# A change to a kernel

A Trainium2 kernel in Tile. Each change is traced through the code before it is run; then its result is given, and at the end why.

## The inputs

From the reference program:

~~~python
D_MODEL = 1024
BATCH = 1
SEQ = 256
DEPTH = 2
D_MIX = D_MODEL
D_RG = D_MIX // 2
RG_BLOCKS = 8
RG_BLOCK_W = D_RG // RG_BLOCKS
CONV_W = 4
RG_C = 8.0
GLA_HEADS = 4
GLA_VD = D_MIX - D_RG
GLA_KD = GLA_VD // 2
GLA_DK = GLA_KD // GLA_HEADS
GLA_DV = GLA_VD // GLA_HEADS
GLA_RANK = 16
GLA_TAU = 16.0
GLA_CHUNK = 64
D_IN = 2 * D_RG + 2 * GLA_KD + 2 * GLA_VD + GLA_RANK
D_FF = 2816
N_EXPERTS = 8
TOP_K = 2
N_DENSE = (DEPTH + 1) // 2
N_MOE = DEPTH // 2
EPS = 1e-6
kernel_name = "hybrid_rglru_gla_moe_adaln_trunk"
_drawn_inputs = setup_inputs
def setup_inputs(seed: int = 0) -> dict:
    key = jax.random.key(seed)
    ks = jax.random.split(key, 32)
    def nrm(k, shape, scale):
        return scale * jax.random.normal(k, shape, jnp.float32)
    a0 = jax.random.uniform(ks[13], (DEPTH, D_RG), jnp.float32, 0.9, 0.999)
    a_root = a0 ** (1.0 / RG_C)
    rg_lambda = jnp.log(a_root) - jnp.log1p(-a_root)
    return {
        "x": nrm(ks[0], (BATCH, SEQ, D_MODEL), 1.0),
        "c": nrm(ks[1], (BATCH, D_MODEL), 1.0),
        "ada_w": nrm(ks[2], (DEPTH, D_MODEL, 6 * D_MODEL), 0.5 * D_MODEL ** -0.5),
        "ada_b": nrm(ks[3], (DEPTH, 6 * D_MODEL), 0.01),
        "norm_mix_g": 1.0 + nrm(ks[4], (DEPTH, D_MODEL), 0.05),
        "norm_ffn_g": 1.0 + nrm(ks[5], (DEPTH, D_MODEL), 0.05),
        "w_in": nrm(ks[6], (DEPTH, D_MODEL, D_IN), D_MODEL ** -0.5),
        "rg_conv_w": nrm(ks[7], (DEPTH, CONV_W, D_RG), CONV_W ** -0.5),
        "rg_conv_b": nrm(ks[8], (DEPTH, D_RG), 0.01),
        "rg_wa": nrm(ks[9], (DEPTH, RG_BLOCKS, RG_BLOCK_W, RG_BLOCK_W), RG_BLOCK_W ** -0.5),
        "rg_ba": nrm(ks[10], (DEPTH, D_RG), 0.01),
        "rg_wx": nrm(ks[11], (DEPTH, RG_BLOCKS, RG_BLOCK_W, RG_BLOCK_W), RG_BLOCK_W ** -0.5),
        "rg_bx": nrm(ks[12], (DEPTH, D_RG), 0.01),
        "rg_lambda": rg_lambda,
        "gla_wg2": nrm(ks[14], (DEPTH, GLA_RANK, GLA_KD), GLA_RANK ** -0.5),
        "gla_bg": nrm(ks[15], (DEPTH, GLA_KD), 0.1),
        "gla_norm_g": 1.0 + nrm(ks[16], (DEPTH, GLA_DV), 0.05),
        "w_out": nrm(ks[17], (DEPTH, D_MIX, D_MODEL), D_MIX ** -0.5),
        "ffn_w1": nrm(ks[18], (N_DENSE, D_MODEL, D_FF), D_MODEL ** -0.5),
        "ffn_w3": nrm(ks[19], (N_DENSE, D_MODEL, D_FF), D_MODEL ** -0.5),
        "ffn_w2": nrm(ks[20], (N_DENSE, D_FF, D_MODEL), D_FF ** -0.5),
        "router_w": nrm(ks[21], (N_MOE, D_MODEL, N_EXPERTS), D_MODEL ** -0.5),
        "moe_w1": nrm(ks[22], (N_MOE, N_EXPERTS, D_MODEL, D_FF), D_MODEL ** -0.5),
        "moe_w3": nrm(ks[23], (N_MOE, N_EXPERTS, D_MODEL, D_FF), D_MODEL ** -0.5),
        "moe_w2": nrm(ks[24], (N_MOE, N_EXPERTS, D_FF, D_MODEL), D_FF ** -0.5),
        "final_g": 1.0 + nrm(ks[25], (D_MODEL,), 0.05),
    }
def setup_inputs(seed=0):
    import zlib
    import numpy as np
    out = dict(_drawn_inputs(seed))
    spreads = {}
    factors = {'rg_conv_b': 4.403, 'rg_ba': 64.0, 'rg_bx': 44.518, 'gla_bg': 3.915, 'gla_norm_g': 3.926}
    for name, (base, spread) in spreads.items():
        noise = np.random.default_rng([zlib.crc32(name.encode()), seed]).standard_normal(out[name].shape)
        drawn = base * np.exp(spread * noise) if base else spread * noise
        out[name] = __import__('jax').numpy.asarray(drawn.astype(out[name].dtype))
    for name, factor in factors.items():
        out[name] = (out[name] * factor).astype(out[name].dtype)
    return out
~~~

## The kernel

This version passes the check below. Parts that the changes do not touch are left out, as marked.

~~~python
from contextlib import ExitStack
import concourse.bass as bass
import concourse.tile as tile
from concourse import mybir
from concourse._compat import with_exitstack
from concourse.masks import make_identity
F32 = mybir.dt.float32
F32R = mybir.dt.float32r
BF16 = mybir.dt.bfloat16
I32 = mybir.dt.int32
AF = mybir.ActivationFunctionType
ALU = mybir.AluOpType
AX = mybir.AxisListType
PSUM = bass.MemoryType.PSUM
P = 128
H = 64
SEQ, D, DEPTH = 256, 1024, 2
NT = SEQ // P
KD = D // P
DFF = 2816
KF = DFF // P
NE = 8
# ... lines 23 to 30 stand in the diff
X_AT = 0
# ... lines 32 to 40 stand in the diff
    off = 0
    for name, n in (
        ("nmg", 16), ("nfg", 16), ("cT", 8), ("convw", 32), ("convb", 8), ("ba", 8),
        ("bx", 8), ("lam", 8), ("bg", 4), ("glag", 2), ("rw", 64), ("ab", 96),
    ):
        _COLS[name] = (off, n)
        off += n
    return off
NCOLS = _plan_cols()
@with_exitstack
def trunk(
    ctx: ExitStack,
# ... lines 53 to 63 left out
    f1: bass.AP,
    f3: bass.AP,
    f2: bass.AP,
    m1: bass.AP,
    m3: bass.AP,
    m2: bass.AP,
    fg: bass.AP,
    out: bass.AP,
):
    nc = tc.nc
    pe, dve, act, pool = nc.tensor, nc.vector, nc.scalar, nc.gpsimd
# ... lines 75 to 82 stand in the diff
    banks = [front.enter_context(tc.tile_pool(name="psa", bufs=4, space=PSUM))]
    uid = [0]
    def nm(s):
        uid[0] += 1
        return f"{s}{uid[0]}"
    def pa():
        return banks[0].tile([P, 512], F32, tag="a", name=nm("pa"))
    def pb():
        return psb.tile([P, 512], F32, tag="b", name=nm("pb"))
    def pm():
        return psm.tile([P, 512], F32, tag="m", name=nm("pm"))
    def const(shape, dt, name, pl=cst):
        return pl.tile(shape, dt, tag=name, name=name)
    BANKS = (pm, pm, pa, pa)
    pools = [rawp]
    once = []
    last_load = []
    def slot():
        if once:
            pl = once.pop(0)
        else:
            pl = pools.pop(0)
            pools.append(pl)
        if callable(pl):
            return pl()
        return pl.tile([P, 2048], F32, tag="raw", name=nm("raw"))
    def load(ap):
        t = slot()
        last_load[:] = [nc.sync.dma_start(t[:], ap)]
        return t
    def split(src, n=1024):
        hi = splp.tile([P, 1024], F32R, tag="whi", name=nm("whi"))
        lo = splp.tile([P, 1024], F32R, tag="wlo", name=nm("wlo"))
        with ExitStack() as order:
            if holds:
                for i in holds.pop(0):
                    order.enter_context(tc.issue_after(i.ins))
            act.activation(hi[:, :n], src, AF.Copy)
            dve.tensor_tensor(lo[:, :n], src, hi[:, :n].bitcast(F32), op=ALU.subtract)
        return hi, lo
    holds = []
    def hold(*plan):
        holds[:] = [behind for n, *behind in plan for _ in range(n)]
    def mm3(ps, l_hi, l_lo, r_hi, r_lo, first, last):
        pe.matmul(ps, l_hi, r_hi, start=first, stop=False)
        pe.matmul(ps, l_hi, r_lo, start=False, stop=False)
        return pe.matmul(ps, l_lo, r_hi, start=False, stop=last)
    cv = const([P, NCOLS], F32, "cv")
    act.dma_start(cv[:], cols)
    xs = const([P, NT, D], F32, "xs")
# ... lines 133 to 143 left out
    cs = const([P, KD], F32, "cs")
    act.activation(cs[:], col("cT", 0, 8), AF.Silu)
    cact = const([P, KD, 32], F32, "cact", pre)
    dve.tensor_copy(cact[:], cs[:].unsqueeze(2).to_broadcast([P, KD, 32]))
# ... lines 148 to 175 left out
    pool.affine_select(cmf[:], cmf[:], pattern=[[1, P]], compare_op=ALU.is_ge, fill=0.0,
                       base=0, channel_multiplier=-1)
# ... lines 178 to 180 left out
    def transpose(o, i):
        return pe.transpose(o, i, ident[:i.shape[0], :i.shape[0]])
    gate_m = const([P, D], F32, "gate_m", pre)
    gate_f = const([P, D], F32, "gate_f")
# ... lines 185 to 188 left out
    def ada(layer, kind, on_dve=True, bank=pb):
        n = ("sh_m", "sc_m", "gt_m", "sh_f", "sc_f", "gt_f").index(kind)
        is_gate = kind[:2] == "gt"
        acc = pre.tile([P, D], F32, tag="acc", name=nm("acc"))
# ... lines 193 to 200 left out
        if not on_dve:
            ps = bank()
# ... lines 203 to 217 left out
        if is_gate:
# ... lines 219 to 221 left out
            dst = gate_m if kind == "gt_m" else gate_f
# ... lines 223 to 229 left out
        else:
            r = P
            if on_dve:
                r = 64
                ps = pm()
# ... lines 235 to 239 left out
            tp = pm()
            for b in range(4):
                transpose(tp[:, b * P:b * P + r], row[:r, b * P:(b + 1) * P])
            tv = tp[:].rearrange("p (b i h c) -> p c i h b", i=2, h=2, c=32)[:, 0]
# ... lines 244 to 256 left out
        queue.extend([g, 4] for g in slices)
    def left():
        return sum(n for _, n in queue)
# ... lines 260 to 262 left out
        for _ in range(n):
# ... lines 264 to 283 left out
    def norm(kind, layer, h_hi, h_lo, alone=False):
        turned = []
# ... lines 286 to 299 left out
        def modulate():
            a, b = mod["sc_" + kind, layer], mod["sh_" + kind, layer]
            marks = []
            for j in range(4):
                tv = turned[j][:].rearrange("p (k t) -> p k t", k=2)
                h = pre.tile([P, 2, SEQ], F32, tag="h32", name=nm("h32"), bufs=2)
                for kk in range(2):
                    k = 2 * j + kk
                    ai = act.activation(h[:, kk, :], tv[:, kk, :], AF.Identity, bias=b[:, k:k + 1],
                                        scale=a[:, k:k + 1])
                o = slice(2 * j, 2 * j + 2)
                dve.tensor_copy(h_hi[:, o, :], h[:])
                di = dve.tensor_tensor(h_lo[:, o, :], h[:], h_hi[:, o, :].bitcast(F32), op=ALU.subtract)
# ... lines 313 to 322 left out
    def stationary_pair(ps, unit, h_hi, h_lo):
        parts = [split(unit[:, 0:1024]), split(unit[:, 1024:2048])]
        pv = ps.rearrange("p (b t) -> p b t", b=2)
        for b in range(2):
            for k in range(KD):
                hi, lo = parts[k // 4]
# ... lines 329 to 334 left out
    def residual(units, l_hi, l_lo, gate, block, n_fill=0, keep=0):
        acc = [[pb(), pb()], [pa(), pa()]]
        n = 2 * len(units)
        def add(k0, parts, t, c):
            for i, (hi, lo) in enumerate(parts):
                k = k0 + i
                last = mm3(acc[t][c][:], l_hi[:, k, t * P:(t + 1) * P], l_lo[:, k, t * P:(t + 1) * P],
                           hi[:, c * 512:(c + 1) * 512], lo[:, c * 512:(c + 1) * 512], k == 0, k == n - 1)
            return last
# ... lines 344 to 353 left out
        parts = parts_of(len(units) - 2) + parts_of(len(units) - 1)
# ... lines 355 to 363 left out
    def mixer(layer, fills, h_hi, h_lo, after_norm, next_block):
        with (tc.tile_pool(name=f"mix{layer}", bufs=1) as mp,
              tc.tile_pool(name=f"mid{layer}", bufs=1, side="right", reuse_waits="tile") as md):
# ... lines 367 to 465 left out
            tp = pm()
            tv = tp[:].rearrange("p (t b c) -> p t b c", t=2, b=2)
# ... lines 468 to 486 left out
            def natural(u0, dst, func):
                ps = [pa(), pa()]
                for i in range(2):
                    w = load_fill(win[layer, u0 + i], fills[u0 + i])
                    for j in range(2):
                        hi, lo = split(w[:, j * 1024:(j + 1) * 1024])
# ... lines 493 to 501 left out
            vg = cst.tile([P, NT, D], F32, tag="xn", name=nm("vg"))
# ... lines 503 to 521 left out
            for i in range(2):
                ps = pa()
# ... lines 524 to 560 left out
            for b in range(2):
                tp = pm()
                tv = tp[:].rearrange("p (h t) -> p h t", h=2)
# ... lines 564 to 572 left out
    def dense(layer, per_unit, h_hi, h_lo, next_block):
        fill(AT_DENSE)
        with tc.tile_pool(name="ffn", bufs=1) as fp:
            a_hi = fp.tile([P, KF, SEQ], F32R, tag="a_hi", name="a_hi")
            a_lo = fp.tile([P, KF, SEQ], F32R, tag="a_lo", name="a_lo")
            for u in range(11):
                p1, p3 = pa(), pa()
# ... lines 580 to 588 left out
            last = residual([f2[i] for i in range(11)], a_hi, a_lo, gate_f, next_block(), n_fill=1, keep=LATE_ADA)
# ... lines 590 to 592 left out
    def router_set():
        layer = DEPTH - 1
        A, B = mod["sc_f", layer], mod["sh_f", layer]
# ... lines 596 to 605 left out
    def router_block():
        rwa, lb = ready["rwa"], ready["lb"]
        l = const([P, NT, NE], F32, "l")
        xT = cst.tile([P, KD, SEQ], F32, tag="xn", name="xT")
# ... lines 610 to 612 left out
        def block(t, c):
# ... lines 614 to 617 left out
            tp = pm()
            tv = tp[:].rearrange("p (k s) -> p k s", k=4)
# ... lines 620 to 634 left out
    def experts():
        A, B = mod["sc_f", DEPTH - 1], mod["sh_f", DEPTH - 1]
        l, rss = ready["l"], ready["rss"]
        front.close()
        banks[:] = [ctx.enter_context(tc.tile_pool(name=n, bufs=b, space=PSUM, reuse_waits="tile"))
                    for n, b in (("psi", 3), ("pso", 1))]
        ep = ctx.enter_context(tc.tile_pool(name="moe", bufs=1, reuse_waits="tile"))
        def et(shape, name, dt=F32, bufs=1):
            return ep.tile(shape, dt, tag=name, name=nm(name), bufs=bufs)
        more = ctx.enter_context(tc.tile_pool(name="more", bufs=MORE, side="right", reuse_waits="tile"))
        first = ctx.enter_context(ExitStack())
        ahead = first.enter_context(tc.tile_pool(name="ahead", bufs=AHEAD, side="right", reuse_waits="tile"))
        once.extend([ahead] * AHEAD + [more] * MORE + [rawp] * RAW_BUFS)
        once.append(lambda: cst.tile([P, 2048], F32, tag="xn", name=nm("raw")))
        once.append(lambda: et([P, 2048], "big"))
        pools[:] = [more] * MORE + [rawp] * RAW_BUFS
        t_hi, t_lo = et([P, NT, D], "t_hi", F32R), et([P, NT, D], "t_lo", F32R)
        tri8 = et([P, NE, NE], "tri8")
        pool.memset(tri8[:], 1.0)
        pool.affine_select(tri8[:], tri8[:], pattern=[[1, NE], [-1, NE]], compare_op=ALU.is_gt, fill=0.0,
                           base=0, channel_multiplier=0)
        gt_, eq_ = et([P, NT, NE, NE], "gt_"), et([P, NT, NE, NE], "eq_")
        le = l[:].unsqueeze(3).to_broadcast([P, NT, NE, NE])
        lj = l[:].unsqueeze(2).to_broadcast([P, NT, NE, NE])
        dve.tensor_tensor(eq_[:], lj, le, op=ALU.is_equal)
        dve.tensor_tensor(eq_[:], eq_[:], tri8[:].unsqueeze(1).to_broadcast([P, NT, NE, NE]), op=ALU.mult)
        dve.tensor_tensor(gt_[:], lj, le, op=ALU.is_gt)
        dve.tensor_tensor(gt_[:], gt_[:], eq_[:], op=ALU.add)
        rank = et([P, NT, NE], "rank")
        dve.tensor_reduce(rank[:], gt_[:], axis=AX.X, op=ALU.add)
        sel = et([P, NT, NE], "sel")
        dve.tensor_scalar(sel[:], rank[:], 2.0, None, op0=ALU.is_lt)
        selb = et([P, NT, NE], "selb", BF16)
        dve.tensor_copy(selb[:], sel[:])
        mx = et([P, NT], "mx")
        dve.tensor_reduce(mx[:], l[:], axis=AX.X, op=ALU.max)
        gates = et([P, NT, NE], "gates")
        dve.tensor_tensor(gates[:], l[:], mx[:].unsqueeze(2).to_broadcast([P, NT, NE]), op=ALU.subtract)
        expd = act.activation(gates[:], gates[:], AF.Exp)
        dve.tensor_tensor(gates[:], gates[:], sel[:], op=ALU.mult)
        den = et([P, NT], "den")
        dve.tensor_reduce(den[:], gates[:], axis=AX.X, op=ALU.add)
        dve.reciprocal(den[:], den[:])
        dve.tensor_tensor(gates[:], gates[:], den[:].unsqueeze(2).to_broadcast([P, NT, NE]), op=ALU.mult)
        tri, oneb = et([P, P], "tri", BF16), et([P, P], "oneb", BF16)
        pool.memset(tri[:], 1.0)
        pool.affine_select(tri[:], tri[:], pattern=[[1, P]], compare_op=ALU.is_gt, fill=0.0,
                           base=0, channel_multiplier=-1)
        pool.memset(oneb[:], 1.0)
        pp = pm()
# ... lines 685 to 688 left out
        pos = et([P, NT, NE], "pos")
        dve.scalar_tensor_tensor(pos[:], pv, 1.0, sel[:], op0=ALU.add, op1=ALU.mult)
        iota_i = et([P, 2, P], "h32", I32, bufs=2)[:, 0, :]
        pool.iota(iota_i, pattern=[[1, P]], base=1, channel_multiplier=0)
        iota = et([P, P], "iota")
        dve.tensor_copy(iota[:], iota_i)
        def turned(oh, dt):
            tp = pm()
            tv = tp[:, :SEQ].rearrange("p (t s) -> p t s", t=NT)
            for t in range(NT):
                transpose(tv[:, t, :], oh[:, t, :].bitcast(F32))
            o = et([P, NT, P], "oht", dt, bufs=4)
            act.activation(o[:], tv, AF.Copy)
            return o
        idx_i = et([P, NE], "idx_i", I32)
# ... lines 704 to 712 stand in the diff
            o = et([P, NE], name)
            m, eq = placed["m"], placed["eq"]
            dve.tensor_tensor(eq[:], m[:], src.unsqueeze(1).to_broadcast(sq), op=ALU.mult)
            dve.tensor_reduce(o[:], eq[:], axis=AX.X, op=ALU.add)
            return o
        def place():
            cnt_ps = pm()
            for t in range(NT):
                pe.matmul(cnt_ps[:, :NE], oneb[:], selb[:, t, :], start=(t == 0), stop=(t == NT - 1))
            cnt, key = et([P, NE], "cnt"), et([P, NE], "key")
            act.activation(cnt[:], cnt_ps[:, :NE], AF.Copy)
            pool.tensor_scalar(key[:], cnt[:], float(NE), None, op0=ALU.mult)
            pool.tensor_tensor(key[:], key[:], idx[:], op=ALU.subtract)
            pool.memset(key[:, 0:1], 2.0 * SEQ * NE)
            kj, ke = key[:].unsqueeze(1).to_broadcast(sq), key[:].unsqueeze(2).to_broadcast(sq)
            m, eq = (ep.tile(sq, F32, tag=n_, name=nm(n_)) for n_ in ("pm_", "pe_"))
            def summed(v):
                for n_ in (4, 2, 1):
                    pool.tensor_tensor(v[:, :, :n_], v[:, :, :n_], v[:, :, n_:2 * n_], op=ALU.add)
                return v[:, :, 0]
            pool.tensor_tensor(m[:], kj, ke, op=ALU.subtract)
            pool.tensor_scalar(m[:], m[:], 0.0, 1.0, op0=ALU.max, op1=ALU.min)
            rank = summed(m)
            pool.tensor_tensor(eq[:], rank.unsqueeze(1).to_broadcast(sq), idx[:].unsqueeze(2).to_broadcast(sq),
                               op=ALU.subtract)
            pool.tensor_tensor(eq[:], eq[:], eq[:], op=ALU.mult)
            pool.tensor_scalar(eq[:], eq[:], 1.0, -1.0, op0=ALU.min, op1=ALU.mult)
            pool.tensor_scalar(m[:], eq[:], 1.0, None, op0=ALU.add)
            pool.tensor_tensor(eq[:], m[:], idx[:].unsqueeze(1).to_broadcast(sq), op=ALU.mult)
            number_i = et([P, NE], "number_i", I32)
            pool.tensor_copy(number_i[:], summed(eq))
            placed.update(m=m, eq=eq, cnt=cnt, number=number_i)
        def place_rest():
            for name, src in (("pos", pos), ("gates", gates)):
                placed[name] = [by_place(src[:, t, :], f"{name}_p{t}") for t in range(NT)]
            over_f = by_place(placed["cnt"][:], "over_f")
            dve.tensor_tensor(over_f[:], over_f[:], cap[:], op=ALU.is_gt)
            over = et([P, NE + 1], "over", I32)
            dve.tensor_copy(over[:, :NE], over_f[:])
            most = et([P, 1], "most")
            dve.tensor_reduce(most[:], over_f[:], axis=AX.X, op=ALU.max)
            dve.tensor_copy(over[:, NE:], most[:])
            past = et([P, NT, NE], "past")
            for t in range(NT):
                dve.tensor_tensor(past[:, t, :], placed["pos"][t][:], cap[:], op=ALU.subtract)
            placed.update(past=past, over=over)
        def of_place(w_, p, u):
            if p and p not in ids:
                with tc.issue_after(last_load[0].ins):
                    ids[p] = nc.values_load(placed["number"][0:1, p:p + 1], engines=(mybir.EngineType.SP,),
                                            min_val=0, max_val=NE - 1)
# ... lines 764 to 792 stand in the diff
                    dve.tensor_scalar(r32[:], rss[t][:], 32.0, None, op0=ALU.mult)
                    with ExitStack() as order:
                        if t == NT - 1:
                            order.enter_context(tc.issue_after(ready["xT"].ins))
                            order.enter_context(tc.issue_after(ohi.ins))
                        act.activation(t_hi[:, t, :], xs[:, t, :], AF.Copy, scale=r32[:])
# ... lines 799 to 982 stand in the diff
                for i in range(2):
# ... lines 984 to 990 stand in the diff
        def steps(p):
            for c in range(6):
                a = inner(p, c)
                def rest_of(c=c, a=a):
# ... lines 995 to 1001 stand in the diff
                    if c == 5 and not wide_place(p) and (p - WIDE) % 2 and p + 1 < NE:
                        prepare(tuple(range(p + 1, min(p + 3, NE))))
                yield rest_of
            acc = None
# ... lines 1006 to 1011 stand in the diff
                            last_gain()
                yield rest_of
        def all_steps(places):
            for p in places:
                yield from steps(p)
        prepare((0,))
        streams = [all_steps(range(WIDE)), all_steps(range(WIDE, NE))]
        left_over = None
        for i in map(int, TURNS):
            rest_of = next(streams[i])
            if left_over:
                left_over()
            left_over = rest_of
        left_over()
        fgt = aa["fgt"]
        fin = et([P, NT, D], "big")
        def last_norm():
            for t in range(NT):
                for c in range(2):
                    square(t, c)
                rs = rms(t)
# ... lines 1033 to 1101 stand in the diff
        return norm(kind, layer, *hs[kind, layer], alone)
    hs = {}
    put(ada(0, "sh_m", *ON[7]), ada(0, "sc_m", *ON[7]))
    fill(X_AT)
    nc.sync.dma_start(xs[:], x.rearrange("(b p) d -> p b d", p=P))
    block, modulate = fresh("m", 0, True)
    for t in range(NT):
        for c in range(2):
            block(t, c)
    rest()
    modulate()
# ... lines 1113 to 1120 left out
def _layouts(np, a):
# ... lines 1122 to 1125 left out
    def k_units(w, cols):
        w = w.reshape(KD, P, -1, 256)
# ... lines 1128 to 1133 left out
    cols = np.concatenate([
# ... lines 1135 to 1137 left out
        a["router_w"][0].reshape(KD, P, NE).transpose(1, 0, 2).reshape(P, KD * NE),
# ... lines 1139 to 1151 left out
    return {
        "x": f(a["x"].reshape(SEQ, D)),
        "cols": f(cols),
        "ada_w": f(a["ada_w"].reshape(DEPTH, 4, 2, P, 6, D).transpose(0, 4, 1, 3, 2, 5).reshape(DEPTH, 6, 4, P, 2 * D)),
        "ada_b": f(a["ada_b"]),
        "win": np.stack([win_units(w) for w in a["w_in"]]),
        "winf": f(a["w_in"][:, :, 2560:].reshape(DEPTH, KD, P, 16).transpose(0, 2, 1, 3).reshape(DEPTH, P, P)),
# ... lines 1159 to 1165 left out
        "m1": np.stack([moe_units(w) for w in a["moe_w1"][0]]),
        "m3": np.stack([moe_units(w) for w in a["moe_w3"][0]]),
# ... lines 1168 to 1170 left out
def kernel(**inputs):
# ... lines 1172 to 1179 left out
    for name, a in laid.items():
        arrays[f"in_{name}_dram"] = a
        args.append(nc.dram_tensor(f"in_{name}_dram", a.shape, _mybir.dt.from_np(a.dtype), kind="ExternalInput").ap())
    args.append(nc.dram_tensor("out_0_dram", (SEQ, D), F32, kind="ExternalOutput").ap())
# ... lines 1184 to 1187 left out
~~~

## The check

Each version is built for the chip and then run in the instruction-level simulator with its race detector on. The run must end, and the outputs must be finite and agree with the reference within bounds. A version can fail by a data race, a semaphore race, a deadlock, NaN or inf, wrong values, a read of memory that it has not written, or a refusal by the build. The simulator fills memory that was never written with NaN and refuses most reads of bytes that still belong to an earlier tile. Tile gives a tile its slot at its first write; tiles of one tag take their slots in the order in which the code first writes them, while other ready work may be reordered; a deadlock over slots is found when the kernel is built. The race detector takes semaphore waits and drains, with what follows from them, as order. Queue order serves between TensorE's matmuls and transposes, except in the row-tile case below; on another engine it does not order a compute instruction's write after an earlier compute instruction's read, whatever the distance. It also counts as data races, when nothing orders them, two engines on one PSUM bank and 32-partition quadrant, reads included; two matmuls from different row tiles of one tiling mode into one bank and quadrant; and two Pool instructions in which different Q7 cores both read or both write the same 16 partitions, the cores being counted from each operand's start partition. A wait on an engine's compute instruction covers its earlier compute instructions. Most reads of SBUF or PSUM bytes last written under another tensor's name are refused, padding included.

## Change 1, to the kernel above

~~~diff
--- before.py
+++ after.py
@@ -23,8 +23,8 @@
 EPS = 1e-6
 TAU = 16.0
 RAW_BUFS = 6
-MORE = 4
-AHEAD = 3
+MORE = 9
+AHEAD = 2
 SPLIT_BUFS = 5
 HOLD_N = {0: (1, 0, 0, 0, 3), "f": (0,), 1: (2, 0, 0, 0, 2)}
 LATE_ADA = 0
@@ -32,9 +32,9 @@
 AT_DENSE = 4
 ON = ((False,), (False,), (True,), (True,), (True,), (True,), (False,), (False,), (False,), (True,))
 FILLS = ((2, 1, 1, 1, 1, 1, 1, 1, 1, 2), (0, 0, 1, 3, 0, 0, 0, 0, 0, 0))
-HOLD_E = (0, 2, 1, 1, 1)
+GROUPS = ((64, 32), (64, 64), (64, 32), (64,), (64,), (64,), (64,), (32,))
+SLOTS = tuple(sum(g) for g in GROUPS)
 WIDE = 3
-Q = 32
 TURNS = "00000" + "110" * 18 + "10" * 4 + "11111"
 _COLS = {}
 def _plan_cols():
@@ -75,8 +75,8 @@
     cst = ctx.enter_context(tc.tile_pool(name="cst", bufs=1))
     wk = ctx.enter_context(tc.tile_pool(name="wk", bufs=2))
     rawp = ctx.enter_context(tc.tile_pool(name="rawp", bufs=RAW_BUFS))
-    splp = ctx.enter_context(tc.tile_pool(name="splp", bufs=SPLIT_BUFS))
     front = ctx.enter_context(ExitStack())
+    splp = front.enter_context(tc.tile_pool(name="splp", bufs=SPLIT_BUFS))
     pre = front.enter_context(tc.tile_pool(name="pre", bufs=1))
     psb = ctx.enter_context(tc.tile_pool(name="psb", bufs=2, space=PSUM))
     psm = ctx.enter_context(tc.tile_pool(name="psm", bufs=2, space=PSUM))
@@ -704,9 +704,8 @@
         pool.iota(idx_i[:], pattern=[[1, NE]], base=0, channel_multiplier=0)
         idx, cap = et([P, NE], "idx"), et([P, NE], "cap")
         pool.tensor_copy(idx[:], idx_i[:])
-        pool.memset(cap[:, :WIDE], float(P))
-        pool.memset(cap[:, WIDE:NE - 1], float(H))
-        pool.memset(cap[:, NE - 1:], float(Q))
+        for p in range(NE):
+            pool.memset(cap[:, p:p + 1], float(SLOTS[p]))
         sq = [P, NE, NE]
         placed, ids = {}, {}
         def by_place(src, name):
@@ -764,29 +763,21 @@
             return w_[0, u] if p == 0 else w_[bass.ds(ids[p], 1), u].rearrange("o p n -> (o p) n")
         def wide_place(p):
             return p < WIDE
-        def slots(p):
-            return P if wide_place(p) else H if p < NE - 1 else Q
         def gate_of(p, t):
             return (gates[:, t, 0:1] if p == 0 else placed["gates"][t][:, p:p + 1])
+        def one_hot(dst, p, t, lo, n):
+            slot_of = pos[:, t, 0:1] if p == 0 else placed["pos"][t][:, p:p + 1]
+            return dve.tensor_scalar(dst, iota[:, lo:lo + n].unsqueeze(1).to_broadcast([P, dst.shape[1], n]), slot_of,
+                                     None, op0=ALU.is_equal)
         xe = {}
         def prepare(places):
-            oh = et([P, NT, 2, P], "oh", F32R)
-            at = {}
-            for i, p in enumerate(places):
-                n = slots(p)
-                lo_ = i * P + (0 if i else P - n)
-                at[p] = lo_, lo_ + n
+            n = sum(SLOTS[p] for p in places)
+            oh = et([P, NT, P], "oh", F32R)
+            at = 0
+            for p in places:
                 for t in range(NT):
-                    slot_of = pos[:, t, 0:1] if p == 0 else placed["pos"][t][:, p:p + 1]
-                    if wide_place(p):
-                        ohi = dve.tensor_scalar(oh[:, t, i, :], iota[:], slot_of, None, op0=ALU.is_equal)
-                    else:
-                        ohi = dve.tensor_scalar(oh[:, t, i, :].rearrange("p (i s) -> p i s", s=n),
-                                                iota[:, :n].unsqueeze(1).to_broadcast([P, P // n, n]), slot_of, None,
-                                                op0=ALU.is_equal)
-            base, end = at[places[0]][0], at[places[-1]][1]
-            n = end - base
-            marks = []
+                    ohi = one_hot(oh[:, t:t + 1, at:at + SLOTS[p]], p, t, 0, SLOTS[p])
+                at += SLOTS[p]
             if places[0] == 0:
                 for t in range(NT):
                     r32 = et([P, 1], f"r32_{t}")
@@ -799,184 +790,117 @@
                         dve.scalar_tensor_tensor(t_lo[:, t, :], xs[:, t, :], r32[:], t_hi[:, t, :].bitcast(F32),
                                                  op0=ALU.mult, op1=ALU.subtract)
                 place()
-            xs_of = {}
             for p in places:
-                if wide_place(p):
-                    xs_of[p] = et([P, KD, P], "x_hi", F32R), et([P, KD, P], "x_lo", F32R)
-                else:
-                    xs_of[p] = et([P, KD, slots(p)], "x_n", bufs=2), None
+                xe[p] = (et([P, KD, SLOTS[p]], "x_w") if wide_place(p) else et([P, KD, SLOTS[p]], "x_n", bufs=2))
             for k in range(0, KD, 2):
                 gp = pm()
                 gv = gp[:, :2 * n].rearrange("p (k s) -> p k s", k=2)
                 for kk in range(2):
                     for i, src in enumerate((t_hi, t_lo)):
                         for t in range(NT):
-                            pe.matmul(gv[:, kk, :], src[:, t, (k + kk) * P:(k + kk + 1) * P],
-                                      oh[:, t].rearrange("p i s -> p (i s)")[:, base:end],
+                            pe.matmul(gv[:, kk, :], src[:, t, (k + kk) * P:(k + kk + 1) * P], oh[:, t, :n],
                                       start=(i + t == 0), stop=(i + t == NT))
+                at = 0
                 for p in places:
-                    r = slice(at[p][0] - base, at[p][1] - base)
-                    x_hi, x_lo = xs_of[p]
-                    dst = et([P, 2, P], "h32", bufs=2)[:] if wide_place(p) else x_hi[:, k:k + 2, :]
                     for kk in range(2):
-                        ai = act.activation(dst[:, kk, :], gv[:, kk, r], AF.Identity,
-                                            bias=B[:, k + kk:k + kk + 1], scale=A[:, k + kk:k + kk + 1])
-                    if not wide_place(p):
-                        continue
-                    dve.tensor_copy(x_hi[:, k:k + 2, :], dst)
-                    di = dve.tensor_tensor(x_lo[:, k:k + 2, :], dst, x_hi[:, k:k + 2, :].bitcast(F32),
-                                           op=ALU.subtract)
-                    marks.append((ai, di))
-            if places[0] == 0:
-                hold((HOLD_E[0],), (HOLD_E[1], expd, ohi), *((n_, *m) for n_, m in zip(HOLD_E[2:], marks)))
-            for i, p in enumerate(places):
-                xe[p] = (*xs_of[p], turned(oh[:, :, i, :], F32R))
-        aa = {}
-        def turn(p, c, a):
+                        act.activation(xe[p][:, k + kk, :], gv[:, kk, at:at + SLOTS[p]], AF.Identity,
+                                       bias=B[:, k + kk:k + kk + 1], scale=A[:, k + kk:k + kk + 1])
+                    at += SLOTS[p]
+        aa, late = {}, []
+        def groups(p):
+            lo = 0
+            for m in GROUPS[p]:
+                yield lo, m, H // m
+                lo += m
+        def spread(p):
+            aa["oht", p] = []
+            for lo, m, _ in groups(p):
+                oh = et([P, NT, P], "ohs", F32R)
+                for t in range(NT):
+                    one_hot(oh[:, t, :].rearrange("p (i s) -> p i s", s=m), p, t, lo, m)
+                aa["oht", p].append(turned(oh, F32R))
+        def turn(p, c, parts):
             n = 4 if c < 5 else 2
-            tp = pm()
-            tv = tp[:].rearrange("p (b s) -> p b s", b=4)
-            for b in range(n):
-                ti = transpose(tv[:, b, :], a[:, b * P:(b + 1) * P])
             o = slice(4 * c, 4 * c + n)
-            if not aa:
+            if "pool" not in aa:
                 first.close()
-                ap_ = ctx.enter_context(tc.tile_pool(name="inner", bufs=1, side="right", reuse_waits="tile"))
-                aa["pool"] = ap_
-            if c == 0 and wide_place(p):
-                for h in ("a_hi", "a_lo"):
-                    aa[h] = aa["pool"].tile([P, KF, P], F32R, tag=h, name=nm(h))
-            if not wide_place(p):
-                m = slots(p)
-                if c == 0:
-                    aa["a_n"] = et([P, KF, m], "big")
+                aa["pool"] = ctx.enter_context(tc.tile_pool(name="inner", bufs=1, side="right", reuse_waits="tile"))
+            if c == 0:
+                shape = [P, KF, SLOTS[p]]
+                aa["a", p] = (aa["pool"].tile(shape, F32, tag="a_w", name=nm("a_w")) if wide_place(p)
+                              else et(shape, "big"))
+            for (lo, m, js), a in zip(groups(p), parts):
+                dst = aa["a", p][:, o, lo:lo + m]
+                tp = pm()
+                tv = tp[:].rearrange("p (b s) -> p b s", b=4)
+                for b in range(n):
+                    ti = transpose(tv[:, b, :], a[:, b * P:(b + 1) * P])
                 g = wk.tile([P, 4, m], F32, tag="s", name=nm("g"))
-                if m == H:
-                    act.activation(g[:, :n, :], tv[:, :n, :H], AF.Silu)
-                    dve.tensor_tensor(aa["a_n"][:, o, :], g[:, :n, :], tv[:, :n, H:], op=ALU.mult)
-                    return
-                both = wk.tile([P, 4, 2, m], F32, tag="s", name=nm("q"))
-                tq = tv.rearrange("p b (i j s) -> p b i j s", i=2, j=2)
-                act.activation(both[:, :n], tq[:, :n, :, 0, :], AF.Copy)
-                dve.tensor_tensor(both[:, :n], both[:, :n], tq[:, :n, :, 1, :], op=ALU.add)
-                ai = act.activation(g[:, :n, :], both[:, :n, 0, :], AF.Silu)
-                di = dve.tensor_tensor(aa["a_n"][:, o, :], g[:, :n, :], both[:, :n, 1, :], op=ALU.mult)
-                aa["late"] = ti, ai, di
-                return
-            a_hi, a_lo = aa["a_hi"], aa["a_lo"]
-            aa["last"] = act.activation(a_hi[:, o, :], tv[:, :n, :], AF.Copy)
-            dve.tensor_tensor(a_lo[:, o, :], tv[:, :n, :], a_hi[:, o, :].bitcast(F32), op=ALU.subtract)
-        def inner_narrow(p, c):
-            x_n = xe[p][0]
-            m = slots(p)
-            js = H // m
-            ps = pa()
+                if js == 1:
+                    ai = act.activation(g[:, :n, :], tv[:, :n, :H], AF.Silu)
+                    di = dve.tensor_tensor(dst, g[:, :n, :], tv[:, :n, H:], op=ALU.mult)
+                else:
+                    both = wk.tile([P, 4, 2, m], F32, tag="s", name=nm("q"))
+                    tq = tv.rearrange("p b (i j s) -> p b i j s", i=2, j=2)
+                    act.activation(both[:, :n], tq[:, :n, :, 0, :], AF.Copy)
+                    dve.tensor_tensor(both[:, :n], both[:, :n], tq[:, :n, :, 1, :], op=ALU.add)
+                    ai = act.activation(g[:, :n, :], both[:, :n, 0, :], AF.Silu)
+                    di = dve.tensor_tensor(dst, g[:, :n, :], both[:, :n, 1, :], op=ALU.mult)
+                late[:] = ti, ai, di
+        def inner(p, c):
+            pss = [pa() for _ in GROUPS[p]]
             n = 512 if c < 5 else 256
             nk = 4 if c < 5 else KD
             for h in range(KD // nk):
-                w1, w3 = (load(of_place(w_, p, 2 * c + h)) for w_ in (m1, m3))
-                for kk in range(nk):
-                    k = nk * h + kk
-                    for i, w in enumerate((w1, w3)):
-                        r = H * i + m * (k % js)
-                        pe.matmul(ps[r:r + m, :n], x_n[:, k, :], w[:, kk * n:(kk + 1) * n],
-                                  start=(k < js), stop=(k >= KD - js))
-            a = wk.tile([P, 512], F32, tag="s", name=nm("s"))
-            act.activation(a[:, :n], ps[:, :n], AF.Copy)
-            return a
-        def inner(e, c):
-            if not wide_place(e):
-                return inner_narrow(e, c)
-            x_hi, x_lo, _ = xe[e]
-            p1, p3 = pa(), pa()
-            if c < 5:
-                n = 512
-                for h in range(2):
-                    for ps, w_ in ((p1, m1), (p3, m3)):
-                        w = load(of_place(w_, e, 2 * c + h))
-                        for j in range(2):
-                            hi, lo = split(w[:, j * 1024:(j + 1) * 1024])
-                            for kk in range(2):
-                                k = 4 * h + 2 * j + kk
-                                mm3(ps[:], x_hi[:, k, :], x_lo[:, k, :], hi[:, kk * 512:(kk + 1) * 512],
-                                    lo[:, kk * 512:(kk + 1) * 512], k == 0, k == KD - 1)
-            else:
-                n = 256
-                for ps, w_ in ((p1, m1), (p3, m3)):
-                    w = load(of_place(w_, e, 10))
-                    for j in range(2):
-                        hi, lo = split(w[:, j * 1024:(j + 1) * 1024])
-                        for kk in range(4):
-                            k = 4 * j + kk
-                            mm3(ps[:, :n], x_hi[:, k, :], x_lo[:, k, :], hi[:, kk * n:(kk + 1) * n],
-                                lo[:, kk * n:(kk + 1) * n], k == 0, k == KD - 1)
-            a = wk.tile([P, 512], F32, tag="s", name=nm("s"))
-            act.activation(a[:, :n], p1[:, :n], AF.Silu)
-            dve.tensor_tensor(a[:, :n], a[:, :n], p3[:, :n], op=ALU.mult)
-            return a
-        def outer(e, units, acc):
-            if not wide_place(e):
-                m = slots(e)
-                js = H // m
-                acc = acc or banks[1].tile([P, 512], F32, tag="o", name=nm("po"))
-                for u in units:
-                    w = load(of_place(m2, e, u))
+                ws = [load(of_place(w_, p, 2 * c + h)) for w_ in (m1, m3)]
+                for kk in range(0, nk, 2):
+                    for (lo, m, js), ps in zip(groups(p), pss):
+                        for k1 in (kk, kk + 1):
+                            k = nk * h + k1
+                            for i, w in enumerate(ws):
+                                r = H * i + m * (k % js)
+                                pe.matmul(ps[r:r + m, :n], xe[p][:, k, lo:lo + m], w[:, k1 * n:(k1 + 1) * n],
+                                          start=(k < js), stop=(k >= KD - js))
+            parts = []
+            for ps in pss:
+                a = wk.tile([P, 512], F32, tag="sw" if wide_place(p) else "s", name=nm("s"))
+                act.activation(a[:, :n], ps[:, :n], AF.Copy)
+                parts.append(a)
+            return parts
+        def outer(p, units, accs):
+            accs = accs or ([pb() for _ in GROUPS[p]] if wide_place(p)
+                            else [banks[1].tile([P, 512], F32, tag="o", name=nm("po"))])
+            for u in units:
+                w = load(of_place(m2, p, u))
+                for (lo, m, js), acc in zip(groups(p), accs):
                     for i in range(2):
                         k = 2 * u + i
                         for c in range(2):
                             r = H * c + m * (k % js)
-                            pe.matmul(acc[r:r + m, :], aa["a_n"][:, k, :],
+                            pe.matmul(acc[r:r + m, :], aa["a", p][:, k, lo:lo + m],
                                       w[:, i * 1024 + c * 512:i * 1024 + (c + 1) * 512],
                                       start=(k < js), stop=(k >= KF - js))
-                return acc
-            acc = acc or [pb(), pb()]
-            def add(k, part, c):
-                s = slice(c * 512, (c + 1) * 512)
-                mm3(acc[c][:], aa["a_hi"][:, k, :], aa["a_lo"][:, k, :], part[0][:, s], part[1][:, s],
-                    k == 0, k == KF - 1)
-            for u in units:
-                w = load(of_place(m2, e, u))
-                parts = [split(w[:, i * 1024:(i + 1) * 1024]) for i in range(2)]
-                if u < 10:
-                    for i in range(2):
-                        for c in range(2):
-                            add(2 * u + i, parts[i], c)
-                else:
-                    for c in range(2):
-                        for i in range(2):
-                            add(2 * u + i, parts[i], c)
-            return acc
-        def scatter(e, acc):
-            oht = xe[e][2]
+            return accs
+        def scatter(p, accs):
             ob = cst.tile([P, NT, D], F32R, tag="xn", name=nm("ob"))
-            def parts(i, src, gate):
+            parts = []
+            for i, acc in enumerate(accs):
                 o_hi, o_lo = ob[:, i, 0:512], ob[:, i, 512:1024]
                 o = wk.tile([P, 512], F32, tag="s", name=nm("o"))
-                dve.tensor_tensor(o[:], src, gate, op=ALU.mult)
+                dve.tensor_tensor(o[:], acc[:], aa["gate_n"][:], op=ALU.mult)
                 act.activation(o_hi, o[:], AF.Copy)
                 dve.tensor_tensor(o_lo, o[:], o_hi.bitcast(F32), op=ALU.subtract)
-                return o_hi, o_lo
-            def add(c, t, sp):
-                s = slice(c * 512, (c + 1) * 512)
-                dve.scalar_tensor_tensor(xs[:, t, s], sp[:], gate_of(e, t), xs[:, t, s], op0=ALU.mult, op1=ALU.add)
-            if wide_place(e):
-                for c in range(2):
-                    o_hi, o_lo = parts(c, acc[c][:], gate_f[:, c * 512:(c + 1) * 512])
-                    for t in range(NT):
-                        sp = pm()
-                        pe.matmul(sp[:], oht[:, t, :], o_hi, start=True, stop=False)
-                        pe.matmul(sp[:], oht[:, t, :], o_lo, start=False, stop=True)
-                        add(c, t, sp)
-                return
-            o_hi, o_lo = parts(0, acc[:], aa["gate_n"][:])
+                parts.extend((aa["oht", p][i], o_) for o_ in (o_hi, o_lo))
             for t in range(NT):
-                sp = [b() for b in ((pa, pa) if t and e == NE - 1 else (pm, pm))]
-                for i, o in enumerate((o_hi, o_lo)):
+                sp = [b() for b in ((pa, pa) if t and p == NE - 1 else (pm, pm))]
+                for i, (oht, o) in enumerate(parts):
                     for c in range(2):
                         r = slice(H * c, H * c + H)
-                        pe.matmul(sp[c][:], oht[r, t, :], o[r], start=(i == 0), stop=(i == 1))
+                        pe.matmul(sp[c][:], oht[r, t, :], o[r], start=(i == 0), stop=(i == len(parts) - 1))
                 for c in range(2):
-                    add(c, t, sp[c])
+                    s = slice(c * 512, (c + 1) * 512)
+                    dve.scalar_tensor_tensor(xs[:, t, s], sp[c][:], gate_of(p, t), xs[:, t, s],
+                                             op0=ALU.mult, op1=ALU.add)
         def gate_halves(behind):
             gn = aa["gate_n"] = et([P, 512], "gate_n")
             with tc.issue_after(behind.ins):
@@ -984,7 +908,7 @@
                     r = slice(H * i, H * i + H)
                     act.activation(gn[r], gate_f[r, i * 512:(i + 1) * 512], AF.Copy)
         def last_gain():
-            fgt = aa["pool"].tile([P, NT, D], F32, tag="a_lo", name="fgt")
+            fgt = aa["pool"].tile([P, NT, D], F32, tag="a_w", name="fgt")
             act.dma_start(fgt[:, 0, :], fg.to_broadcast([P, D]))
             act.activation(fgt[:, 1, :], fgt[:, 0, :], AF.Copy, scale=32.0)
             aa["fgt"] = fgt[:, 1, :]
@@ -995,7 +919,7 @@
                     turn(p, c, a)
                     if p == 0 and c == 1:
                         place_rest()
-                        gate_halves(aa["last"])
+                        gate_halves(late[1])
                         prepare((WIDE, WIDE + 1))
                     if c == 5 and wide_place(p) and p + 1 < WIDE:
                         prepare((p + 1,))
@@ -1006,6 +930,8 @@
             for units in ((0, 1, 2, 3), (4, 5, 6, 7), (8, 9, 10)):
                 acc = outer(p, units, acc)
                 def rest_of(u=units[-1], acc=acc):
+                    if u == 7:
+                        spread(p)
                     if u == 10:
                         scatter(p, acc)
                         if p == WIDE - 1:
@@ -1033,69 +959,73 @@
                 dve.scalar_tensor_tensor(fin[:, t, :], xs[:, t, :], rs[:], fgt, op0=ALU.mult, op1=ALU.mult)
                 nc.sync.dma_start(out[t * P:(t + 1) * P, :], fin[:, t, :])
         last_norm()
+        def past_slots(e, begin):
+            oh = et([P, NT, P], "oh")
+            for t in range(NT):
+                dve.tensor_scalar(oh[:, t, :], iota[:], placed["past"][:, t, e:e + 1], -float(begin), op0=ALU.subtract,
+                                  op1=ALU.is_equal)
+            h = et([P, KD, P], "x_w")
+            for q in range(2):
+                gp = pm()
+                gv = gp[:].rearrange("p (k s) -> p k s", k=4)
+                for kk in range(4):
+                    k = 4 * q + kk
+                    for i, src in enumerate((t_hi, t_lo)):
+                        for t in range(NT):
+                            pe.matmul(gv[:, kk, :], src[:, t, k * P:(k + 1) * P].bitcast(F32), oh[:, t, :],
+                                      start=(i + t == 0), stop=(i + t == NT))
+                for kk in range(4):
+                    k = 4 * q + kk
+                    act.activation(h[:, k, :], gv[:, kk, :], AF.Identity, bias=B[:, k:k + 1], scale=A[:, k:k + 1])
+            oht = turned(oh, F32)
+            aT = aa["pool"].tile([P, KF, P], F32, tag="a_w", name=nm("aT"))
+            for c in range(6):
+                n = 512 if c < 5 else 256
+                nk = 4 if c < 5 else 8
+                p1, p3 = pa(), pa()
+                for hh in range(KD // nk):
+                    for ps, w_ in ((p1, m1), (p3, m3)):
+                        w = load(of_place(w_, e, 2 * c + hh))
+                        for kk in range(nk):
+                            k = nk * hh + kk
+                            pe.matmul(ps[:, :n], h[:, k, :], w[:, kk * n:(kk + 1) * n],
+                                      start=(k == 0), stop=(k == KD - 1))
+                a = wk.tile([P, 512], F32, tag="s", name=nm("s"))
+                act.activation(a[:, :n], p1[:, :n], AF.Silu)
+                dve.tensor_tensor(a[:, :n], a[:, :n], p3[:, :n], op=ALU.mult)
+                nb = n // P
+                tp = pm()
+                tv = tp[:].rearrange("p (b s) -> p b s", b=4)
+                for b in range(nb):
+                    transpose(tv[:, b, :], a[:, b * P:(b + 1) * P])
+                act.activation(aT[:, 4 * c:4 * c + nb, :], tv[:, :nb, :], AF.Copy)
+            acc = [pb(), pb()]
+            for u in range(11):
+                w = load(of_place(m2, e, u))
+                for i in range(2):
+                    k = 2 * u + i
+                    for c in range(2):
+                        pe.matmul(acc[c][:], aT[:, k, :], w[:, i * 1024 + c * 512:i * 1024 + (c + 1) * 512],
+                                  start=(k == 0), stop=(k == KF - 1))
+            for c in range(2):
+                s = slice(c * 512, (c + 1) * 512)
+                o = wk.tile([P, 512], F32, tag="s", name=nm("oo"))
+                dve.tensor_tensor(o[:], acc[c][:], gate_f[:, s], op=ALU.mult)
+                for t in range(NT):
+                    sp = pm()
+                    pe.matmul(sp[:], oht[:, t, :], o[:], start=True, stop=True)
+                    dve.scalar_tensor_tensor(xs[:, t, s], sp[:], gate_of(e, t), xs[:, t, s],
+                                             op0=ALU.mult, op1=ALU.add)
         with ExitStack() as order:
-            for i in (*aa["late"], last_load[0]):
+            for i in (*late, last_load[0]):
                 order.enter_context(tc.issue_after(i.ins))
             flag = nc.values_load(placed["over"][0:1, NE:NE + 1], min_val=0, max_val=1)
         with tc.If(flag > 0):
             for e in range(NE):
                 mine = nc.values_load(placed["over"][0:1, e:e + 1], min_val=0, max_val=1)
                 with tc.If(mine > 0):
-                    oh = et([P, NT, P], "oh")
-                    for t in range(NT):
-                        dve.tensor_scalar(oh[:, t, :], iota[:], placed["past"][:, t, e:e + 1], None, op0=ALU.is_equal)
-                    h = et([P, KD, P], "x_hi")
-                    for q in range(2):
-                        gp = pm()
-                        gv = gp[:].rearrange("p (k s) -> p k s", k=4)
-                        for kk in range(4):
-                            k = 4 * q + kk
-                            for i, src in enumerate((t_hi, t_lo)):
-                                for t in range(NT):
-                                    pe.matmul(gv[:, kk, :], src[:, t, k * P:(k + 1) * P].bitcast(F32), oh[:, t, :],
-                                              start=(i + t == 0), stop=(i + t == NT))
-                        for kk in range(4):
-                            k = 4 * q + kk
-                            act.activation(h[:, k, :], gv[:, kk, :], AF.Identity, bias=B[:, k:k + 1], scale=A[:, k:k + 1])
-                    oht = turned(oh, F32)
-                    aT = aa["pool"].tile([P, KF, P], F32, tag="a_hi", name=nm("aT"))
-                    for c in range(6):
-                        n = 512 if c < 5 else 256
-                        nk = 4 if c < 5 else 8
-                        p1, p3 = pa(), pa()
-                        for hh in range(KD // nk):
-                            for ps, w_ in ((p1, m1), (p3, m3)):
-                                w = load(of_place(w_, e, 2 * c + hh))
-                                for kk in range(nk):
-                                    k = nk * hh + kk
-                                    pe.matmul(ps[:, :n], h[:, k, :], w[:, kk * n:(kk + 1) * n],
-                                              start=(k == 0), stop=(k == KD - 1))
-                        a = wk.tile([P, 512], F32, tag="s", name=nm("s"))
-                        act.activation(a[:, :n], p1[:, :n], AF.Silu)
-                        dve.tensor_tensor(a[:, :n], a[:, :n], p3[:, :n], op=ALU.mult)
-                        nb = n // P
-                        tp = pm()
-                        tv = tp[:].rearrange("p (b s) -> p b s", b=4)
-                        for b in range(nb):
-                            transpose(tv[:, b, :], a[:, b * P:(b + 1) * P])
-                        act.activation(aT[:, 4 * c:4 * c + nb, :], tv[:, :nb, :], AF.Copy)
-                    acc = [pb(), pb()]
-                    for u in range(11):
-                        w = load(of_place(m2, e, u))
-                        for i in range(2):
-                            k = 2 * u + i
-                            for c in range(2):
-                                pe.matmul(acc[c][:], aT[:, k, :], w[:, i * 1024 + c * 512:i * 1024 + (c + 1) * 512],
-                                          start=(k == 0), stop=(k == KF - 1))
-                    for c in range(2):
-                        s = slice(c * 512, (c + 1) * 512)
-                        o = wk.tile([P, 512], F32, tag="s", name=nm("oo"))
-                        dve.tensor_tensor(o[:], acc[c][:], gate_f[:, s], op=ALU.mult)
-                        for t in range(NT):
-                            sp = pm()
-                            pe.matmul(sp[:], oht[:, t, :], o[:], start=True, stop=True)
-                            dve.scalar_tensor_tensor(xs[:, t, s], sp[:], gate_of(e, t), xs[:, t, s],
-                                                     op0=ALU.mult, op1=ALU.add)
+                    for begin in range(0, (SEQ if e < WIDE else 2 * SEQ // e) - SLOTS[e], P):
+                        past_slots(e, begin)
             last_norm()
     def fresh(kind, layer, alone=False):
         hs[kind, layer] = wide("wide_hi"), wide("wide_lo")
~~~

### Trace

1. The diff, hunk by hunk.
 - Constants: `MORE` 4→9, `AHEAD` 3→2, and `GROUPS`/`SLOTS` give 96, 128, 96, 64, 64, 64, 64, 32 slots per place.
 - `splp` moves from `ctx` to `front`.
 - `cap` is filled per place.
 - `one_hot` is new, and `prepare` packs places side by side in an `oh` of [P, NT, P]. Tags `x_hi`/`x_lo` become `x_w`.
 - `groups`, `spread` (tags `ohs`, `oht`) and `turn` (tags `a_w`, `big`, `s`) are rewritten.
 - `inner` (banks `pa`, tags `sw`/`s`), `outer` (`pb` or `pso`) and `scatter` now share one path for wide and narrow places.
 - `fgt` moves from tag `a_lo` to `a_w`.
 - `gate_halves(late[1])`, and `spread(p)` at `u == 7`.
 - The overflow body becomes `past_slots(e, begin)`, with `h` in `x_w` and `aT` in `a_w`.

2. `splp` in `front`: is `split` called after `front.close()`? The rewritten expert code has no `split` call, and `hold` is gone there too. `splp` is opened before `pre` on the same stack, so they close in nesting order.

3. Space in the expert phase. `splp` frees 5 × 2 × 4096 = 40960 B. `more` adds 5 × 8192 = 40960 B and `ahead` drops 8192 B. `x_w` is 4096 B against 8192 B for the two tiles it replaces. `sw` adds 2 × 2048 B to `wk`. `oh` shrinks by 1024 B and `ohs` adds 1024 B. The `inner` pool needs 11264 B where it needed 22528 B. Growth is not positive here. In the front phase `wk` might hold 4096 B more; that total cannot be formed because its tiles are left out.

4. One-hot indices. `iota` begins at 1 and selected `pos` is 1-based, so `iota[:, lo:lo + n]` equal to `pos` picks ranks lo+1..lo+n. In place 0, group 0 covers ranks 1..64 and group 1 covers 65..96. `prepare((0,))` writes `oh[:, t:t + 1, 0:96]` and reads `oh[:, t, :96]`. `prepare((3, 4))` writes 128 columns and reads 128. No unwritten column is read. `spread` writes all 128 columns of `ohs` before `turned`, by 2 repeats of 64 or 4 of 32.

5. `inner` on PSUM. Place 0, c = 0: two `pa` banks of the three in `psi`. Group 0 (m = 64, js = 1) writes rows 0–63 from `w1` and 64–127 from `w3`, with `start` at k = 0. Group 1 (m = 32, js = 2) writes rows 0, 32, 64 and 96 in turn, with `start` at k = 0 and 1. The Trainium skill's page on PSUM says a starting matmul clears has-written bits over the bank on only the quadrants it writes, so these starts do not disturb one another. At k = 6 and 7 the stops fall. Each matmul contracts all 128 rows, so no row-tile conflict arises.

6. Slots of `sw` (2 buffers). `inner(0, 1)` writes two more `sw` tiles before `turn(0, 0)` is emitted. Does it lock? `turn(0, 0)` needs only the older `sw` tiles and `pm` slots for its transposes, and these can be scheduled while the later copies wait. The older tiles are then released.

7. Slots of `s` (2 buffers). A narrow `a` can be live while a wide turn wants `both` and `g` for its m = 32 group. `both` takes the second slot; `g` waits for the narrow `a`. That `a` is released by its own transposes, which depend on `a` and a `pm` slot, not on `g`. The wide `tp` is free after the add into `both`. So progress exists.

8. `turn` layout. For m = 32, `tq` splits 128 columns into i = 2 (w1, w3), j = 2 (partial sums) and 32 slots; copy plus add sums the halves. DVE reads at most one PSUM operand each time. `dst` is the group's column range in `aa["a", p]`, so `outer` reads only written columns; `turn(p, 5)` fills k = 20, 21 before units 8–10 are emitted.

9. `scatter`. Wide places use two `pb` accumulators, rows laid out as in `inner`. `ob[:, i, ...]` with i = 0, 1 fits NT = 2. Bank `sp[0]` sees only rows 0–63 as contraction and `sp[1]` only 64–127, so two row tiles do not share a bank. `gate_n` is written at p = 0, c = 1, long before the first scatter. `aa["oht", p]` is filled at u = 7, before u = 10.

10. Raw slots. `once` now holds 2 + 9 + 6 + 2 = 19 entries. Loads 18 and 19 fall in `inner(0, 4)`, and use `xn` and `big`. The next writers are `ob` in `scatter(0)` and `aa["a", 3]`, both emitted later, so these close in emission order. `ahead` is closed in the first `turn`, and its two tiles belong to `inner(0, 0)`, emitted earlier.

11. Overflow arithmetic. `iota - past == -begin` means `past = iota + begin`. Place 0 has 256 − 96 = 160, so begins 0 and 128; place 1 begins at 0 only; place 3 has 170 − 64 = 106, one pass; place 7 has 73 − 32 = 41, one pass. Coverage is right, and unselected tokens have a negative `past`.

12. Tag `a_w` across the tail. The pool is opened with `bufs=1`. Its writers in code order are `aa["a", 0]`, `aa["a", 1]`, `aa["a", 2]`, then `fgt = aa["pool"].tile([P, NT, D], F32, tag="a_w", name="fgt")`, then each `aT = aa["pool"].tile([P, KF, P], F32, tag="a_w", ...)` in `past_slots`. The three `a` tiles are dead in turn: `outer(2, (8, 9, 10))` is emitted before `last_gain()`. Is `fgt` dead when `aT` is first written?

13. `aa["fgt"] = fgt[:, 1, :]` is kept as a view, and `fgt = aa["fgt"]` is read by `last_norm`: `dve.scalar_tensor_tensor(fin[:, t, :], xs[:, t, :], rs[:], fgt, ...)`. `last_norm()` runs once before the overflow branch and again as the last line inside `with tc.If(flag > 0)`, after all the `past_slots` calls. So the accessors of tile `fgt` include instructions traced after every `aT`.

14. Following the wait: the first `act.activation(aT[:, 4 * c:4 * c + nb, :], ...)` with e = 0, c = 0 needs the only `a_w` slot. That slot is released when all accessors of `fgt` have run, the second `last_norm` among them. The second `last_norm` reads `xs`, which the `dve.scalar_tensor_tensor(xs[:, t, s], sp[:], ...)` of `past_slots` writes from `acc`, computed from `aT`. It is thus behind `aT` by data, and `aT` is behind it by slot. Reordering other ready work does not open this loop. Before the change, `aT` used `a_hi` and `fgt` used `a_lo`, separate slots, so no such loop existed.

15. Could the branch be skipped for these inputs? The body of `tc.If` is still traced and scheduled, and a slot deadlock is found at build time, so the runtime value of `flag` is irrelevant.

16. Weighing. The layouts, PSUM groups and the `s`/`sw` rotations trace cleanly; front-phase space is the only unseen item. The cycle between `aT` and `fgt` over the single `a_w` slot is certain on every schedule and precedes any simulation. The forecast is a deadlock found when the kernel is built.

Verdict before the run: it deadlocks (chance of passing: 3 in 100).

### Result

The version deadlocked.

~~~text
DeadlockException: Deadlock detected!
Tile aT1323_8102 (needed by I-8050, BassTileConditionalBlock from kernel.py::1026) is waiting for a slot of tag 'a_w' of pool 'inner' (bufs=1); all of that tag's slots are held by fgt_7858.
If the tiles on a line above must be live at the same time, raise bufs= for their tag or give some of them another tag.
  line 1114, in kernel: with _tile.TileContext(nc, schedule_with_timeline_sim=True) as tc:
~~~

## Trying a fix

Step 14 found it: `aT1323_8102`, needed by block `I-8050`, waits for the only `a_w` slot of pool `inner`, held by `fgt_7858`. The gain must outlive every `aT`, so it needs its own tag; at 8192 B this costs less than a second 11264 B buffer.

~~~diff
--- before.py
+++ after.py
@@ -909,5 +909,5 @@
                     act.activation(gn[r], gate_f[r, i * 512:(i + 1) * 512], AF.Copy)
         def last_gain():
-            fgt = aa["pool"].tile([P, NT, D], F32, tag="a_w", name="fgt")
+            fgt = aa["pool"].tile([P, NT, D], F32, tag="fgt", name="fgt")
             act.dma_start(fgt[:, 0, :], fg.to_broadcast([P, D]))
             act.activation(fgt[:, 1, :], fgt[:, 0, :], AF.Copy, scale=32.0)
~~~

With its own slot `fgt` survives both calls of `last_norm`, and the first `aT` follows only the finished `a` tiles. Pool `inner` grows to 11264 + 8192 = 19456 B. That exceeds the 16384 B of `ahead`, but stays below the former 24576 B, while `wk` and `moe` together do not grow. The remaining risk is a race or wrong value that the build failure hid, since nothing was simulated; the printed layouts trace cleanly, so a pass is likely. Chance of passing: 84 in 100.

The patched version passed the check.

The run confirms that the build ends and the outputs agree in the simulator; the patched version was not run on a chip. The patch cures the fault for the check: `fgt` and `aT` hold separate slots. It gives up 8192 B of what merging the tags saved in pool `inner`. A separate tag for `aT` would also serve, at 11264 B. The run does not show whether the overflow branch ran.

## Why change 1 failed

Tile generates a tile's release after all its accessors, those in a later conditional body included, and a tag with `bufs=1` gives the next tile its slot only after that release. The slot count is in the code and the message. A tile written before such a body and read at its end therefore cannot share its only slot with a tile first written earlier in that body. In the first kernel the tags `a_lo` and `a_hi` kept the two apart.

On a chip. The build stops while the instructions are being ordered, so no program exists and nothing reaches a chip.

The trace in hindsight. The forecast was right; steps 12 to 14 decided it, and step 15 correctly set aside the runtime value of `flag`. Recounted and holding: 40960 B freed against 40960 B added, 19 entries in `once`, loads 18 and 19 in `inner(0, 4)`, and overflows of 160 (two passes), 106 and 41 slots. Step 3 left front-phase space open because tiles are left out. The patched version leaves `wk` and the front phase as change 1 made them and passes, which settles that doubt. Its pass also bears out steps 6 and 7: the build found no deadlock over the `s` or `sw` slots.

To carry over. When a change merges tags with bufs=1, list every accessor of each tile under the tag, including code repeated inside a later conditional body, and check that no tile written before that body and accessed in it holds the slot that an instruction of that body needs.
